# A change to a kernel

A Trainium2 kernel in raw Bass. Each change is traced through the code before it is run; then its result is given, and at the end why.

## The inputs

From the reference program:

~~~python
D_MODEL = 1024
BATCH = 1
SEQ = 128
DEPTH = 2
DEC_BATCH = 1
DEC_SEQ = 128
PAST_LEN = 128
GRID_W = 64
BLOCK = 128
WINDOW = 128
ROPE_BASE = 10000.0
A_HEADS = 8
A_KV_HEADS = 2
A_GROUP = A_HEADS // A_KV_HEADS
A_HEAD_DIM = 64
A_SCALE = A_HEAD_DIM ** -0.5
MLA_HEADS = 8
MLA_Q_RANK = 256
MLA_KV_RANK = 128
MLA_NOPE_DIM = 64
MLA_ROPE_DIM = 32
MLA_V_DIM = 64
MLA_SCALE = (MLA_NOPE_DIM + MLA_ROPE_DIM) ** -0.5
A_Q_W = A_HEADS * A_HEAD_DIM
A_KV_W = A_KV_HEADS * A_HEAD_DIM
AB_SPLITS = (A_Q_W, A_Q_W + A_KV_W, A_Q_W + 2 * A_KV_W,
             A_Q_W + 2 * A_KV_W + MLA_Q_RANK,
             A_Q_W + 2 * A_KV_W + MLA_Q_RANK + MLA_KV_RANK)
AB_IN_W = A_Q_W + 2 * A_KV_W + MLA_Q_RANK + MLA_KV_RANK + MLA_ROPE_DIM
AB_OUT_W = A_Q_W + MLA_HEADS * MLA_V_DIM
S5_WIDTH = D_MODEL
S5_GROUP_CH = 16
S5_GROUPS = S5_WIDTH // S5_GROUP_CH
S5_STATE = 64
N_EXPERTS = 64
TOP_K = 6
EXPERT_FF = 128
SHARED_FF = 128
ROUTED_SCALE = 2.5
N_EVEN = (DEPTH + 1) // 2
LN_EPS = 1e-5
~~~

The reference program's inputs, by name, type and shape:

~~~text
x_prompt: float32 [1, 128, 1024]
x_sample: float32 [1, 128, 1024]
c: float32 [1, 1024]
cache_attn_k: float32 [1, 1, 128, 2, 64]
cache_attn_v: float32 [1, 1, 128, 2, 64]
cache_mla_ckv: float32 [1, 1, 128, 128]
cache_mla_krope: float32 [1, 1, 128, 32]
state_ssm: float32 [1, 1, 2, 2, 64, 64]
c_ctx: float32 [1024]
ada_w: float32 [2, 1024, 6144]
ada_b: float32 [2, 6144]
ln_mix_g: float32 [2, 1024]
ln_mix_b: float32 [2, 1024]
ln_ffn_g: float32 [2, 1024]
ln_ffn_b: float32 [2, 1024]
w_in_ab: float32 [1, 1024, 1184]
attn_sink: float32 [1, 8]
mla_q_norm: float32 [1, 256]
mla_kv_norm: float32 [1, 128]
mla_w_uq: float32 [1, 256, 768]
mla_w_ukv: float32 [1, 128, 1024]
w_out_ab: float32 [1, 1024, 1024]
w_in_c: float32 [1, 1024, 1024]
s5_lam_re: float32 [1, 2, 64, 64]
s5_lam_im: float32 [1, 2, 64, 64]
s5_log_dt: float32 [1, 2, 64]
s5_b_re: float32 [1, 2, 64, 64, 16]
s5_b_im: float32 [1, 2, 64, 64, 16]
s5_c_re: float32 [1, 2, 64, 16, 64]
s5_c_im: float32 [1, 2, 64, 16, 64]
s5_d: float32 [1, 1024]
w_out_c: float32 [1, 1024, 2048]
router_w: float32 [2, 1024, 64]
router_bias: float32 [2, 64]
exp_w_gate: float32 [2, 64, 1024, 128]
exp_w_up: float32 [2, 64, 1024, 128]
exp_w_down: float32 [2, 64, 128, 1024]
sh_w_gate: float32 [2, 1024, 128]
sh_w_up: float32 [2, 1024, 128]
sh_w_down: float32 [2, 128, 1024]
~~~

## The kernel

This version passes the check below. Parts that the changes do not touch are left out, as marked.

~~~python
import math
from contextlib import ExitStack
import numpy as np
import concourse.bass as bass
from concourse import mybir
F32 = mybir.dt.float32
F32R = mybir.dt.float32r
U32 = mybir.dt.uint32
ALU = mybir.AluOpType
ACT = mybir.ActivationFunctionType
AX_X = mybir.AxisListType.X
P = 128
D = 1024
KD = D // P
TOK = 128
REQ = 2
# ... lines 17 to 29 left out
NE, TOPK, FF = 64, 6, 128
# ... lines 31 to 34 left out
SLOT = 3 * KD * FF
SIDE = 8
GRID_W, ROPE_BASE = 64, 10000.0
G5, C5, P5 = 64, 16, 64
CH = 8
NC5 = TOK // CH
CC = CH * C5
RJ = REQ * NC5
NAT = G5 // 4
PFW = 140
def wait(eng, sem, value):
    if not isinstance(value, int) or value > 0:
        eng.wait_ge(sem, value)
# ... lines 48 to 94 left out
def build(nc, t, outs):
# ... lines 96 to 98 left out
    with top:
# ... lines 100 to 102 left out
        def sem(name):
            layer_sems.append(nc.alloc_semaphore(name=name))
            return layer_sems[-1]
        def lasting_sem(name):
            return nc.alloc_semaphore(name=name)
        PS = top.enter_context(nc.psum_tensor("PS", [P, 8, 512], F32))
# ... lines 109 to 114 left out
        raw = [sb(f"raw{i}", [P, SLOT]) for i in range(RING)]
# ... lines 116 to 120 left out
        et_d = nc.dram_tensor("s5_into_state", [P, NAT, 1024], F32, kind="Internal").ap()
        f_d = nc.dram_tensor("s5_from_state", [P, NAT, 1024], F32, kind="Internal").ap()
        kt_d = nc.dram_tensor("s5_inside_taps", [C5, 4, 15, NAT * C5], F32, kind="Internal").ap()
# ... lines 124 to 172 left out
        def part_gate(sp, w, landed, tile=None):
# ... lines 174 to 176 left out
        class Modulate:
            def __init__(self, name, s, scope, columns_ready=None, channel=lambda k: slice(k, D, KD), hl=None):
                self.s = s
                self.HT = sb(name + "_HT", [P, KD, REQ * TOK], F32, scope)
                hl = sb(name + "_HThl", [P, 2, KD, REQ * TOK], F32R, scope) if hl is None else hl
# ... lines 182 to 188 stand in the diff
                for r in range(REQ):
                    for half in range(2):
                        for i in range(4):
                            k = half * 4 + i
                            mm = pe.transpose(PS[:, 2 * r + half, i * P:(i + 1) * P], X[:, r, self.channel(k)], ident)
# ... lines 194 to 215 stand in the diff
            pe.matmul(out, ah, bh, start=start, stop=False, skip_group_check=True)
            pe.matmul(out, ah, bl, start=False, stop=False, skip_group_check=True)
            return pe.matmul(out, al, bh, start=False, stop=stop, skip_group_check=True)
        class Norm:
            def __init__(self, name, l, ffn, banks, out_ready, scope, g_ap, b_ap, tmp=None, gb=None, gate=None):
# ... lines 221 to 238 left out
            def vector(self, dve):
                def gated(r):
                    self.out_ready(dve, r)
                    for n in range(2):
                        at = slice(n * 512, n * 512 + 512)
# ... lines 244 to 270 left out
            def scalar(self, act):
                act.wait_ge(s_eps, 1)
                act_step(act, act.activation(self.rs[:, 0, 3:4], eps[:, 0:1], ACT.Sqrt))
                for r in range(REQ):
                    act.wait_ge(self.var, r + 1)
                    act.activation(self.rs[:, r, 0:1], self.mv[:, r, 1:2], ACT.Sqrt, bias=eps[:, 0:1]).then_inc(self.std, 1)
                    if r == 0:
                        act.wait_ge(self.coef, 1)
                        act.activation(self.tmp[:, r, :], self.tmp[:, r, :], ACT.Identity, bias=self.rs[:, r, 2:3],
                                       scale=self.rs[:, r, 1:2]).then_inc(self.unit, 1)
# ... lines 281 to 287 left out
        class Project:
            def __init__(self, name, w, width, count, bank, lh, ll, scope, evac):
                self.name, self.width, self.count, self.bank, self.lh, self.ll, self.evac = name, width, count, bank, lh, ll, evac
                self.view = w.rearrange("(p k) n -> p k n", k=KD)
                self.wh = [sb(f"{name}_wh{i}", [P, KD, width], F32R, scope) for i in range(2)]
                self.wl = [sb(f"{name}_wl{i}", [P, KD, width], F32R, scope) for i in range(2)]
                self.landed = [sem(f"{name}_landed{i}") for i in range(RING)]
                self.hi, self.lo = sem(name + "_high"), sem(name + "_low")
                self.mm = sem(name + "_multiplied")
                self.ready = [sem(f"{name}_out{r}") for r in range(REQ)]
            def raw(self, b):
                return raw[b % RING][:, 0:KD * self.width].rearrange("p (k n) -> p k n", k=KD)
# ... lines 300 to 305 stand in the diff
                for b in range(RING, self.count):
                    sp.wait_ge(self.lo, b - RING + 1)
                    self.load(sp, b)
# ... lines 309 to 316 stand in the diff
            def scalar(self, act, first=0):
                for b in range(first, self.count + 1):
                    if b < self.count:
                        self.high(act, b)
                        self.act_between(act, b)
                    if b and self.evac:
                        act.wait_ge(self.mm, 2 * b - 1)
                        self.evac(act, b - 1, 0).then_inc(self.ready[0], 1)
            def vector(self, dve, first=0):
                for b in range(first, self.count + 1):
                    if b < self.count:
                        self.low(dve, b)
                        self.dve_between(dve, b)
                    if b and self.evac:
                        dve.wait_ge(self.mm, 2 * b)
                        self.evac(dve, b - 1, 1).then_inc(self.ready[1], 1)
# ... lines 333 to 341 stand in the diff
                                self.pe_half(pe, b, r)
                            mm = three(pe, out, self.lh[:, k, at], self.ll[:, k, at], self.wh[b % 2][:, k, :], self.wl[b % 2][:, k, :],
                                       start=(n == 0), stop=(n == KD - 1))
                        mm.then_inc(self.mm, 1)
        class Turn:
            def __init__(self, name, src, oh, ol):
                self.src, self.oh, self.ol = src, oh, ol
                self.turned, self.hi, self.lo = sem(name + "_turned"), sem(name + "_high"), sem(name + "_low")
# ... lines 350 to 356 left out
            def scalar(self, act):
                for q in range(4):
                    act.wait_ge(self.turned, q + 1)
                    act.activation(self.oh[:, q % 2 * 4:q % 2 * 4 + 4, q // 2 * TOK:q // 2 * TOK + TOK],
                                   PS[:, q, :].rearrange("p (k t) -> p k t", k=4), ACT.Copy).then_inc(self.hi, 1)
            def vector(self, dve):
                for q in range(4):
                    dve.wait_ge(self.hi, q + 1)
                    at = (slice(None), slice(q % 2 * 4, q % 2 * 4 + 4), slice(q // 2 * TOK, q // 2 * TOK + TOK))
                    dve.tensor_tensor(self.ol[at], PS[:, q, :].rearrange("p (k t) -> p k t", k=4), self.oh[at].bitcast(F32),
                                      ALU.subtract).then_inc(self.lo, 1)
        class Attend:
            def __init__(self, name, QT, KT, V, dim, scale, sink, merged, at, bufs):
                self.n, self.QT, self.KT, self.V, self.dim, self.scale, self.sink, self.merged, self.at = \
                    name, QT, KT, V, dim, scale, sink, merged, at
                self.Pb, self.PT = bufs
                self.st = sb(name + "_softmax", [P, 8, REQ, H], F32, mix_scope[0])
                self.scores, self.maxed = sem(name + "_scores"), sem(name + "_negmax")
                self.probs, self.tot, self.es = sem(name + "_probs"), sem(name + "_rowsums"), sem(name + "_sink_exp")
                self.pturn, self.pt = sem(name + "_probs_turned"), [sem(f"{name}_probsT{i}") for i in range(2)]
                self.pv, self.done = sem(name + "_values"), sem(name + "_merged")
# ... lines 378 to 446 left out
            def scalar(self, act):
                st = self.st
                for r in range(REQ):
                    act.wait_ge(self.maxed, r + 1)
                    for h in range(H):
                        w = TOK * (1 + r)
                        base = h * TOK if r == 0 else H * TOK + 2 * h * TOK
                        act.activation(self.Pb[:, base:base + w], self.sbank(r)[:, h, :], ACT.Exp, bias=st[:, 1, r, h:h + 1],
                                       scale=self.scale, accum_out=st[:, 4, r, h:h + 1]).then_inc(self.probs, 1)
                    if self.sink is not None:
                        act.activation(st[:, 5, r, :], st[:, 3, r, :], ACT.Exp).then_inc(self.es, 1)
                for c in (0, 2, 4):
                    act.wait_ge(self.pturn, c + 1)
                    bank = [6, 7, 0, 1, 2, 3][c]
                    act.activation(self.PT[:, 4 * c * P:4 * (c + 1) * P], PS[:, bank, :], ACT.Copy).then_inc(self.pt[0], 1)
# ... lines 462 to 495 left out
            def scalar(self, act):
                S = self.S
                act.wait_ge(self.landed, 32)
                act.activation(S(0), self.par[:, 2, :], ACT.Exp).then_inc(self.waves, 1)
                act.wait_ge(self.made, 1)
                act.activation(S(5), S(3), ACT.Exp).then_inc(self.waves, 1)
                act.activation(S(6), S(3), ACT.Exp, scale=-1.0).then_inc(self.waves, 1)
                act.wait_ge(self.made, 2)
                act.activation(S(7), S(10), ACT.Sin).then_inc(self.waves, 1)
                act.activation(S(8), S(14), ACT.Sin).then_inc(self.waves, 1)
# ... lines 506 to 654 left out
        def mixer0(project_in, project_out_holder):
# ... lines 656 to 659 left out
            with ExitStack() as scope:
                columns0 = sem("mix0_columns_ready")
# ... lines 662 to 668 stand in the diff
                c_landed, c_zero = sem("conditioning_landed"), sem("conditioning_zeroed")
                b_zero, b_landed = sem("mix0_bias_zeroed"), sem("mix0_bias_landed")
                w_landed, w_used = [sem(f"mix0_slice_landed{j}") for j in range(RING)], sem("mix0_slices_used")
                rows_ready, turned = sem("mix0_rows_ready"), sem("mix0_columns_turned")
                w_view = t["ada_w"][0].rearrange("(p k) n -> p k n", k=KD)
                s5 = S5Tables(scope, mod, project_in)
                def mix0_slice(sp, k):
                    sp.dma_start(raw[k % RING][:, 0:2 * D], w_view[:, k, 0:2 * D]).then_inc(w_landed[k % RING], 16)
                with nc.Block() as block:
# ... lines 678 to 715 left out
                    def _(pe):
# ... lines 717 to 730 left out
                                           start=True, stop=True)
# ... lines 732 to 738 stand in the diff
                    def _(act):
# ... lines 740 to 746 left out
                        act.wait_ge(pr.p.ready[0], pr.p.count)
# ... lines 748 to 770 left out
            with ExitStack() as scope:
# ... lines 772 to 774 left out
                QT = sb("QT", [QK, REQ, H, TOK], F32, scope)
                KT = sb("KT", [QK, H, 3, TOK], F32, scope)
# ... lines 777 to 1087 left out
            def __init__(self, name, w, width, count, bank, lh, ll, evac, landed=None):
                self.name, self.width, self.count, self.bank, self.lh, self.ll, self.evac = name, width, count, bank, lh, ll, evac
                self.view = w.rearrange("(p k) n -> p k n", k=KD)
                self.landed = landed or [sem(f"{name}_landed{i}") for i in range(RING)]
                self.hi, self.lo = sem(name + "_high"), sem(name + "_low")
                self.mm = sem(name + "_multiplied")
                self.ready = [sem(f"{name}_out{r}") for r in range(REQ)]
# ... lines 1095 to 1098 left out
        class SideParts:
            def __init__(self, scope):
                self.ring = sb("side_slices", [P, RING, D], F32, scope)
                self.bias = sb("side_bias", [P, 256], F32, scope)
                self.rows = sb("side_rows", [P, 256], F32, scope)
# ... lines 1104 to 1142 left out
            def vector(self, dve, i):
                n, step = divmod(i - FIRST - SIDE, SIDE)
                w = W_SIDE + n
                if 0 <= n < N_SIDE and step == 0:
                    dve.wait_ge(part_used, SIDE * (w + 1))
                    dve.wait_ge(part_bias_landed, 32 * (w + 1))
                    dve.wait_ge(part_stored, 32 * w)
                    part_rows(dve, w, self.rows, 2, self.bias).then_inc(part_ready, 1)
# ... lines 1151 to 1154 left out
                part_product(pe, 2, y, self.ring[:, y % RING, :]).then_inc(part_used, 1)
# ... lines 1156 to 1175 stand in the diff
                self.kt_step, self.kt_done, self.kt_stored = sem("s5_centre_step"), sem("s5_taps_done"), sem("s5_taps_stored")
            def halves(self, i):
                f = i - self.FIRST_F
                return [f] if 0 <= f < 32 else []
# ... lines 1180 to 1186 stand in the diff
            def load_f(self, sp, m):
# ... lines 1188 to 1191 left out
                sp.dma_start(self.B0, t["s5_b0"][:, m, :]).then_inc(self.b_in, 16)
# ... lines 1193 to 1210 stand in the diff
                    if f % 2:
# ... lines 1212 to 1233 left out
            def gpsimd(self, pool):
# ... lines 1235 to 1242 left out
                pool.tensor_tensor(centre, centre, self.KT.rearrange("p (a c) -> p a c", c=C5), ALU.add).then_inc(self.kt_done, 1)
            def ready(self, dve):
                dve.memset(self.TM[:, 0:1], 0.0).then_inc(self.k_out, 1)
            def taps_out(self, dve, m):
                dve.wait_ge(self.k_mm, m + 1)
                dve.tensor_copy(self.taps[:, :, m, :], PS[:, 3, 0:P].rearrange("p (s c) -> p s c", s=CH)).then_inc(self.k_out, 1)
            def head(self, dve, i):
                m, odd = divmod(i - self.FIRST_F - 3, 2)
# ... lines 1251 to 1259 stand in the diff
                rr, ri = [self.RT[b][:, :, i, :].unsqueeze(2).to_broadcast([P, 2, 2, P]) for i in range(2)]
                dve.tensor_tensor(out, self.BT[b], rr, ALU.mult)
                dve_step(dve, dve.tensor_tensor(tm, self.BT[b][:, :, ::-1, :], ri, ALU.mult))
                dve.tensor_tensor(out[:, :, 0, :], out[:, :, 0, :], tm[:, :, 0, :], ALU.subtract)
                dve.tensor_tensor(out[:, :, 1, :], out[:, :, 1, :], tm[:, :, 1, :], ALU.add).then_inc(self.e_built, 1)
# ... lines 1265 to 1292 left out
            def vector(self, dve, i):
                for e in self.pieces(i):
                    self.into_state(dve, e)
                for f in self.halves(i):
                    self.from_state(dve, f)
# ... lines 1298 to 1305 left out
        class Moe:
            def __init__(self, l):
                self.l = l
                n = f"moe{l}_"
                self.landed = [sem(f"{n}weights_landed{i}") for i in range(RING)]
            def load_weights(self, sp, it, j):
# ... lines 1312 to 1316 left out
                for i in range(2):
                    sp.dma_start(raw[j][:, i * D:(i + 1) * D], src[i].rearrange("(p k) f -> p (k f)", k=KD)).then_inc(self.landed[j], 16)
                sp.dma_start(raw[j][:, 2 * D:3 * D], src[2]).then_inc(self.landed[j], 16)
            def run(self, prefetch, final):
# ... lines 1321 to 1329 left out
                GRPS = (NE - RING) // RING
# ... lines 1331 to 1337 stand in the diff
                    dl = [sb(f"{n}down_l{i}", [P, D], F32R, scope) for i in range(2)]
                    gb = [sb(f"{n}gate_b{i}", [P, REQ * TOK], F32, scope) for i in range(RING)]
                    sg = [sb(f"{n}silu{i}", [P, REQ * TOK], F32, scope) for i in range(2)]
                    pr = [sb(f"{n}prod{i}", [P, REQ * TOK], F32, scope) for i in range(2)]
# ... lines 1342 to 1344 left out
                    rw = sb(n + "router", [P, KD, NE], F32, scope)
                    rwh = sb(n + "router_h", [P, KD, NE], F32R, scope)
                    rwl = sb(n + "router_l", [P, KD, NE], F32R, scope)
# ... lines 1348 to 1369 left out
                    def split_up_high(act, it, j):
                        act.wait_ge(self.landed[j], it * 48 + 48)
                        wait(act, s["up_multiplied"], it * RING + j - 1)
                        act.activation(uh[j % 2][:, :, :, :].rearrange("p a k f -> p (a k f)"), raw[j][:, 0:2 * D], ACT.Copy).then_inc(s["up_high"], 1)
# ... lines 1374 to 1378 left out
                    def split_up_low(dve, it, j):
                        dve.wait_ge(s["up_high"], it * RING + j + 1)
                        dve.tensor_tensor(ul[j % 2][:, :, :, :].rearrange("p a k f -> p (a k f)"), raw[j][:, 0:2 * D],
                                          uh[j % 2][:, :, :, :].rearrange("p a k f -> p (a k f)").bitcast(F32), ALU.subtract).then_inc(s["up_low"], 1)
                    def split_down_low(dve, it, j):
                        dve.wait_ge(s["down_high"], it * RING + j + 1)
                        dve.tensor_tensor(dl[j % 2][:, :], raw[j][:, 2 * D:3 * D], dh[j % 2][:, :].bitcast(F32), ALU.subtract).then_inc(s["down_low"], 1)
                    with nc.Block() as block:
                        @block.sync
                        def _(sp):
                            sp.dma_start(rw[:, :, :], t["router_w"][l].rearrange("(p k) e -> p k e", k=KD)).then_inc(s["router_landed"], 16)
                            sp.dma_start(rb[:, :], t["router_bias"][l:l + 1, :].partition_broadcast(P)).then_inc(s["router_landed"], 16)
                            norm.sync(sp)
                            if side:
                                side.first(sp)
# ... lines 1394 to 1399 stand in the diff
                            def load(it, j):
                                i = it * RING + j
                                if i >= RING:
# ... lines 1403 to 1405 left out
                                    wait(sp, s["gated"], i - RING)
# ... lines 1407 to 1412 left out
                            for n in range(1, RING + 1):
                                if prefetch:
                                    sp.wait_ge(s["down_low"], NE - RING + n + 1)
# ... lines 1416 to 1423 left out
                            if final:
# ... lines 1425 to 1427 left out
# ... lines 1428 to 1437 stand in the diff
                            act.activation(scT[:, :], PS[0:NE, 2, 0:REQ * TOK], ACT.Sigmoid).then_inc(s["router_scores"], 1)
                            def item(it, j, first=False, last=False):
# ... lines 1440 to 1443 left out
                                wait(act, s["product"], i - 1)
# ... lines 1445 to 1450 left out
                            act.activation(gT[:, :], PS[0:NE, 2, 0:REQ * TOK], ACT.Copy).then_inc(s["gatesT"], 1)
# ... lines 1452 to 1459 left out
                        def _(pool):
                            if side:
                                s5.gpsimd(pool)
                            norm.gpsimd(pool)
                        @block.vector
                        def _(dve):
# ... lines 1466 to 1475 stand in the diff
                            dve_step(dve, dve.tensor_tensor(sel[:, :, :], sc[:, :, :], rb[:, :].unsqueeze(1).to_broadcast([P, REQ, NE]), ALU.add))
# ... lines 1477 to 1491 left out
                            def item(it, j, last=False, shared=False):
# ... lines 1493 to 1511 left out
                                dve.tensor_tensor(hl[b][:, :], hg[b][:, :], hh[b][:, :].bitcast(F32), ALU.subtract).then_inc(s["hidden_low"], 1)
                                if not last:
                                    split_down_low(dve, *following(it, j))
                            for i in range(NE + 1):
# ... lines 1516 to 1518 left out
                                item(i // RING, i % RING, shared=(i == 0), last=(i == NE))
                                if side:
                                    s5.vector(dve, i)
                            norm.vector(dve)
# ... lines 1523 to 1533 stand in the diff
                                for r in range(REQ):
                                    mm = pe.transpose(PS[:, 3, r * NE:(r + 1) * NE], scT[:, r * TOK:(r + 1) * TOK], ident[0:NE, 0:NE])
                                mm.then_inc(s["scores_turned"], 1)
                            def up(i, b, between=None):
                                pe.wait_ge(s["up_low"], i + 1)
                                wait(pe, s["product"], i - 1)
# ... lines 1540 to 1546 left out
                            def down(i, b, first=False, last=False):
                                pe.wait_ge(s["hidden_low"], i + 1)
                                pe.wait_ge(s["down_low"], i + 1)
                                for r in range(REQ):
                                    at = slice(r * TOK, r * TOK + TOK)
# ... lines 1552 to 1603 left out
        def run_layer1():
            with ExitStack() as scope:
                w_in = LateProject("w_in_c", t["w_in_c"][0], 256, 4, lambda b, r: PS[:, (2 * b + r) % 8, 0:256], None, None, None, w_in_c_landed)
# ... lines 1607 to 1614 left out
                mod = Modulate("mix1_mod", 0, scope, columns_ready=(mix1_columns, 64), hl=hl)
                V = sb("s5_rows", [P, 2048], F32, scope)
                MF = sb("s5_inside", [P, 3 * 2048], F32, scope)
# ... lines 1618 to 1623 left out
                HS = sb("s5_end", [P, P], F32, scope)
                HSt = sb("s5_end_t", [P, P], F32, scope)
# ... lines 1626 to 1632 stand in the diff
                u_rows = mod.HT[:, :, :].rearrange("p k t -> p (k t)").rearrange("p (r d) -> p r d", r=REQ)
                Gf = mod.HT
                V2 = Ur[:, :, :, :].rearrange("p a q x -> p (a q x)").rearrange("p (s x) -> p s x", s=CH)
# ... lines 1636 to 1646 left out
                def inside_matrix(a, q):
                    home = V[:, :] if q == 3 else MF[:, 2048 * q:2048 * q + 2048]
# ... lines 1649 to 1654 left out
                m_landed, sc_landed = [sem(f"s5_inside_landed{i}") for i in range(2)], sem("s5_scan_tables_landed")
                v_landed = [sem(f"s5_rows_landed{b}") for b in range(4)]
                u_mm, u_ready, ur_ready = sem("s5_u_turned"), sem("s5_u_ready"), sem("s5_u_reversed_ready")
                z_mm, zr_ready = sem("s5_z_multiplied"), [sem("s5_z_rows_act"), sem("s5_z_rows_dve")]
# ... lines 1659 to 1663 left out
                sigm, glu = sem("gate_sigmoid"), sem("glu_ready")
# ... lines 1665 to 1670 stand in the diff
                    return copy(Z[:, :, 32 * h:32 * h + 32].rearrange("p j x -> p x j"), PS[:, z_bank(h), :].rearrange("p (x j) -> p x j", j=NC5))
                def y_rows(copy, b):
                    return copy(V2[:, :, 64 * b:64 * b + 64].rearrange("n s (a c) -> n a s c", a=4),
                                PS[:, b, :].rearrange("n (a s c) -> n a s c", a=4, s=CH))
                with nc.Block() as block:
                    @block.sync
                    def _(sp):
# ... lines 1678 to 1680 left out
                        sp.dma_start(N1[:, :].rearrange("p (a x) -> p a x", a=4), et_d[:, 12:16, :]).then_inc(et_tail, 16)
                        def into(j):
                            sp.wait_ge(w_in.lo, j + 1)
                            sp.dma_start(raw[j][:, 0:2048].rearrange("p (a x) -> p a x", a=2), et_d[:, 3 * j + 1:3 * j + 3, :]).then_inc(et_landed[j], 16)
                        def rows(b):
                            for r in range(REQ):
# ... lines 1687 to 1692 stand in the diff
                        into(2)
                        rows(1)
# ... lines 1695 to 1712 stand in the diff
# ... lines 1713 to 1719 left out
                        for j in range(RING):
                            sp.wait_ge(w_out.lo, 5 + j)
                            moes[1].load_weights(sp, 0, j)
# ... lines 1723 to 1729 stand in the diff
                                pe.wait_ge(w_in.ready[b], 1)
                            else:
                                pe.wait_ge(w_in.ready[b - 2], 2)
# ... lines 1733 to 1735 left out
                            mm.then_inc(u_mm, 1)
# ... lines 1737 to 1771 left out
                        for a in range(NAT):
# ... lines 1773 to 1775 left out
                            for i in range(2):
                                for q in range(4):
                                    at = ((a * 2 + i) * 4 + q) * RJ
# ... lines 1779 to 1791 left out
                        w_out.tensor(pe)
# ... lines 1793 to 1804 stand in the diff
                            act.wait_ge(z_mm, h + 1)
# ... lines 1806 to 1813 left out
                        for j in range(NC5):
                            src = sc[:, 512:768] if j == 0 else X5[:, j % 2, :]
                            wait(act, x_ready, j)
# ... lines 1817 to 1825 left out
                        for half in range(2):
                            act.wait_ge(yt_mm, half + 1)
                            turned = PS[:, 4 + 2 * half:6 + 2 * half, :].rearrange("p b (s q n) -> p (b s) q n", s=4, q=4)
# ... lines 1829 to 1840 left out
                        norm.gpsimd(pool)
# ... lines 1842 to 1854 stand in the diff
                            dve.wait_ge(z_mm, h + 1)
# ... lines 1856 to 1862 left out
                        grid = lambda ap: ap.rearrange("p (a i x) -> p a i x", a=NAT, i=2)
                        for j in range(NC5):
# ... lines 1865 to 1873 left out
                            else:
                                first = A.rearrange("p (a i q r) -> p a i q r", a=NAT, i=2, q=4)[:, :, :, :, 0]
                                turned = HS[:, :].rearrange("p (i q a) -> p a i q", i=2, q=4)
# ... lines 1877 to 1886 left out
                        for half in range(2):
                            dve.wait_ge(gelu, 4 * half + 4)
                            at = slice(half, KD, 2)
# ... lines 1890 to 1939 left out
~~~

## The check

Each version is built for the chip and then run in the instruction-level simulator with its race detector on. The run must end, and the outputs must be finite and agree with the reference within bounds. A version can fail by a data race, a semaphore race, a deadlock, NaN or inf, wrong values, a read of memory that it has not written, or a refusal by the build. The simulator fills memory that was never written with NaN and refuses most reads of bytes that still belong to an earlier tile.

## Change 1, to the kernel above

~~~diff
--- before.py
+++ after.py
@@ -182,7 +182,7 @@
                 self.h, self.l = hl[:, 0, :, :], hl[:, 1, :, :]
                 self.turned = sem(name + "_turned")
                 self.mod = [sem(f"{name}_modulated{r}") for r in range(REQ)]
-                self.hi = sem(name + "_high")
+                self.hi = [sem(f"{name}_high{r}") for r in range(REQ)]
                 self.lo = sem(name + "_low")
                 self.columns_ready, self.channel = columns_ready, channel
             def tensor(self, pe):
@@ -194,22 +194,26 @@
                         mm.then_inc(self.turned, 1)
             def scalar(self, act):
                 act.wait_ge(*self.columns_ready)
-                act.wait_ge(self.turned, 2)
                 for k in range(KD):
+                    if k % 4 == 0:
+                        act.wait_ge(self.turned, k // 4 + 1)
                     act.activation(self.HT[:, k, 0:TOK], PS[:, k // 4, k % 4 * P:k % 4 * P + P], ACT.Identity,
                                    bias=COL[:, self.s, 0, k:k + 1], scale=COL[:, self.s + 1, 0, k:k + 1]).then_inc(self.mod[0], 1)
                 act.wait_ge(self.mod[0], KD)
-                act.activation(self.h[:, :, 0:TOK], self.HT[:, :, 0:TOK], ACT.Copy).then_inc(self.hi, 1)
-                act.wait_ge(self.mod[1], KD)
-                act.activation(self.h[:, :, TOK:], self.HT[:, :, TOK:], ACT.Copy).then_inc(self.hi, 1)
-            def vector(self, dve):
+                act.activation(self.h[:, :, 0:TOK], self.HT[:, :, 0:TOK], ACT.Copy).then_inc(self.hi[0], 1)
+            def vector(self, dve, between=None):
                 dve.wait_ge(*self.columns_ready)
-                dve.wait_ge(self.turned, 4)
                 for k in range(KD):
+                    if k % 4 == 0:
+                        dve.wait_ge(self.turned, k // 4 + 3)
                     dve.tensor_scalar(self.HT[:, k, TOK:], PS[:, 2 + k // 4, k % 4 * P:k % 4 * P + P],
                                       COL[:, self.s + 1, 1, k:k + 1], COL[:, self.s, 1, k:k + 1], ALU.mult, ALU.add).then_inc(self.mod[1], 1)
+                dve.wait_ge(self.mod[1], KD)
+                dve.tensor_copy(self.h[:, :, TOK:], self.HT[:, :, TOK:]).then_inc(self.hi[1], 1)
+                if between:
+                    between()
                 for r in range(REQ):
-                    dve.wait_ge(self.hi, r + 1)
+                    dve.wait_ge(self.hi[r], 1)
                     at = slice(r * TOK, (r + 1) * TOK)
                     dve.tensor_tensor(self.l[:, :, at], self.HT[:, :, at], self.h[:, :, at].bitcast(F32), ALU.subtract).then_inc(self.lo, 1)
         def three(pe, out, ah, al, bh, bl, start, stop):
@@ -300,6 +304,8 @@
             def load(self, sp, b):
                 sp.dma_start(self.raw(b), self.view[:, :, b * self.width:(b + 1) * self.width]).then_inc(self.landed[b % RING], 16)
             act_between = dve_between = pe_before = lambda self, eng, b: None
+            fresh = None
+            half_hi = half_lo = None
             order = tuple(range(KD))
             pe_half = lambda self, pe, b, r: None
             def sync(self, sp):
@@ -309,8 +315,20 @@
             def high(self, act, b):
                 act.wait_ge(self.landed[b % RING], 16 * (b // RING + 1))
                 wait(act, self.mm, 2 * (b - 1))
+                if b == 0 and self.half_hi:
+                    act.activation(self.wh[0][:, 0:KD // 2, :], self.raw(0)[:, 0:KD // 2, :], ACT.Copy).then_inc(self.half_hi, 1)
+                    act.activation(self.wh[0][:, KD // 2:, :], self.raw(0)[:, KD // 2:, :], ACT.Copy).then_inc(self.hi, 1)
+                    return
                 act.activation(self.wh[b % 2][:, :, :], self.raw(b), ACT.Copy).then_inc(self.hi, 1)
             def low(self, dve, b):
+                if b == 0 and self.half_hi:
+                    dve.wait_ge(self.half_hi, 1)
+                    dve.tensor_tensor(self.wl[0][:, 0:KD // 2, :], self.raw(0)[:, 0:KD // 2, :], self.wh[0][:, 0:KD // 2, :].bitcast(F32),
+                                      ALU.subtract).then_inc(self.half_lo, 1)
+                    dve.wait_ge(self.hi, 1)
+                    dve.tensor_tensor(self.wl[0][:, KD // 2:, :], self.raw(0)[:, KD // 2:, :], self.wh[0][:, KD // 2:, :].bitcast(F32),
+                                      ALU.subtract).then_inc(self.lo, 1)
+                    return
                 dve.wait_ge(self.hi, b + 1)
                 dve.tensor_tensor(self.wl[b % 2][:, :, :], self.raw(b), self.wh[b % 2][:, :, :].bitcast(F32),
                                   ALU.subtract).then_inc(self.lo, 1)
@@ -333,9 +351,25 @@
             def tensor(self, pe):
                 for b in range(self.count):
                     self.pe_before(pe, b)
-                    pe.wait_ge(self.lo, b + 1)
+                    if b == 0 and self.half_lo:
+                        pe.wait_ge(self.half_lo, 1)
+                    else:
+                        pe.wait_ge(self.lo, b + 1)
                     for r in range(REQ):
                         out = self.bank(b, r)
+                        if b == 0 and self.fresh:
+                            at = slice(r * TOK, r * TOK + TOK)
+                            pe.wait_ge(self.fresh.hi[r], 1)
+                            for k in range(KD):
+                                if r == 0 and k == KD // 2:
+                                    pe.wait_ge(self.lo, 1)
+                                pe.matmul(out, self.lh[:, k, at], self.wh[0][:, k, :], start=(k == 0), stop=False, skip_group_check=True)
+                                pe.matmul(out, self.lh[:, k, at], self.wl[0][:, k, :], start=False, stop=False, skip_group_check=True)
+                            pe.wait_ge(self.fresh.lo, r + 1)
+                            for k in range(KD):
+                                mm = pe.matmul(out, self.ll[:, k, at], self.wh[0][:, k, :], start=False, stop=(k == KD - 1), skip_group_check=True)
+                            mm.then_inc(self.mm, 1)
+                            continue
                         for n, k in enumerate(self.order):
                             at = slice(r * TOK, r * TOK + TOK)
                             if n == KD // 2:
@@ -662,7 +696,8 @@
                 mod = Modulate("mix0_mod", 0, scope, columns_ready=(columns0, 2), channel=lambda k: slice(k * P, k * P + P))
                 pr = project_in
                 pr.alloc(scope)
-                pr.p.lh, pr.p.ll = mod.h, mod.l
+                pr.p.lh, pr.p.ll, pr.p.fresh = mod.h, mod.l, mod
+                pr.p.half_hi, pr.p.half_lo = sem("w_in_ab_first_high"), sem("w_in_ab_first_low")
                 craw = sb("conditioning_raw", [P, REQ, KD], F32, scope)
                 bias0 = sb("mix0_bias", [P, 512], F32, scope)
                 rows0 = sb("mix0_rows", [P, 512], F32, scope)
@@ -732,7 +767,6 @@
                         mm.then_inc(turned, 1)
                         pe.wait_ge(columns0, 2)
                         s5.tensor(pe)
-                        pe.wait_ge(mod.lo, 2)
                         pr.p.pe_before = lambda pe, b: pe.wait_ge(s5.spill, s5.ROWS) if b == 2 else None
                         pr.p.tensor(pe)
                     @block.scalar
@@ -1156,20 +1190,23 @@
         class S5Build:
             FIRST_F, E_AHEAD, F_AHEAD = 31, 4, 5
             E_ITEMS = sorted(list(range(3, 31)) + [10, 14, 18, 26])
-            def __init__(self, scope):
+            def __init__(self, scope, spare):
                 mem = G[:, :, :, :].rearrange("p a r d -> p (a r d)")
                 at = lambda a, n: mem[:, a:a + n]
                 self.TM = at(0, 512)
-                self.RT = [at(512 + 512 * i, 512).rearrange("p (q i x) -> p q i x", q=2, i=2) for i in range(2)]
-                self.BT = [at(1536 + 512 * i, 512).rearrange("p (q i x) -> p q i x", q=2, i=2) for i in range(2)]
-                self.ET = [at(2560 + 512 * i, 512) for i in range(2)]
+                extra = lambda a: spare[:, a:a + 512]
+                grid = lambda x: x.rearrange("p (q i x) -> p q i x", q=2, i=2)
+                self.RT = [grid(at(512, 512)), grid(at(1024, 512)), grid(extra(0))]
+                self.BT = [grid(at(1536, 512)), grid(at(2048, 512)), grid(extra(512))]
+                self.ET = [at(2560, 512), at(3072, 512), extra(1024)]
                 self.FT = [at(512 + 1024 * i, 1024) for i in range(2)]
                 self.B0, self.E0 = at(2560, 256), at(2816, 256)
                 self.CP = [at(3584, 256 + PFW), at(3072, 256 + PFW)]
                 self.KT, self.DD = at(512, 256), at(768, 256)
                 self.taps = sb("s5_taps", [P, CH, NAT, C5], F32, scope)
                 pair = lambda n: [sem(f"s5_{n}{i}") for i in range(2)]
-                self.e_in, self.e_built, self.e_stored = pair("e_inputs"), sem("s5_e_built"), pair("e_stored")
+                three = lambda n: [sem(f"s5_{n}{i}") for i in range(3)]
+                self.e_in, self.e_built, self.e_stored = three("e_inputs"), sem("s5_e_built"), three("e_stored")
                 self.f_in, self.b_in, self.f_built, self.f_stored = pair("f_inputs"), sem("s5_b0_landed"), sem("s5_f_built"), pair("f_stored")
                 self.e0_step, self.k_mm, self.k_out = sem("s5_e0_step"), sem("s5_taps_multiplied"), sem("s5_taps_out")
                 self.kt_zero, self.kt_landed, self.dd_landed = sem("s5_centre_zeroed"), sem("s5_centre_landed"), sem("s5_skip_landed")
@@ -1180,7 +1217,7 @@
             def pieces(self, i):
                 return [e for e in range(32) if self.E_ITEMS[e] == i]
             def load_e(self, sp, e):
-                b = e % 2
+                b = e % 3
                 sp.dma_start(self.BT[b].rearrange("p q i x -> p (q i x)"), t["s5_bt"][:, 512 * e:512 * e + 512]).then_inc(self.e_in[b], 16)
                 rows = rows_d[:, 2 * e:2 * e + 2, :].rearrange("s a x -> s (a x)").unsqueeze(1).to_broadcast([CH, C5, 512])
                 sp.dma_start(self.RT[b].rearrange("p q i x -> p (q i x)"), rows).then_inc(self.e_in[b], 16)
@@ -1193,18 +1230,20 @@
             def first(self, sp):
                 self.load_e(sp, 0)
                 self.load_e(sp, 1)
+            def third(self, sp):
+                self.load_e(sp, 2)
             def sync(self, sp, i):
                 for e in self.pieces(i - self.E_AHEAD):
                     sp.wait_ge(self.e_built, e + 1)
-                    sp.dma_start(et_d[:, e // 2, e % 2 * 512:e % 2 * 512 + 512], self.ET[e % 2]).then_inc(self.e_stored[e % 2], 16)
-                    if e + 2 < 32:
-                        self.load_e(sp, e + 2)
+                    sp.dma_start(et_d[:, e // 2, e % 2 * 512:e % 2 * 512 + 512], self.ET[e % 3]).then_inc(self.e_stored[e % 3], 16)
+                    if e + 3 < 32:
+                        self.load_e(sp, e + 3)
                     if e == 27:
                         self.load_f(sp, 0)
                 done = i - self.F_AHEAD
                 if done == self.FIRST_F:
-                    for b in range(2):
-                        sp.wait_ge(self.e_stored[b], 16 * 16)
+                    for b in range(3):
+                        sp.wait_ge(self.e_stored[b], 16 * ((34 - b) // 3))
                     self.load_b(sp, 0)
                     self.load_f(sp, 1)
                 for f in self.halves(done):
@@ -1251,9 +1290,9 @@
                 if m >= 0 and not odd:
                     self.taps_out(dve, m)
             def into_state(self, dve, e):
-                b = e % 2
-                dve.wait_ge(self.e_in[b], 32 * (e // 2 + 1))
-                wait(dve, self.e_stored[b], 16 * (e // 2))
+                b = e % 3
+                dve.wait_ge(self.e_in[b], 32 * (e // 3 + 1))
+                wait(dve, self.e_stored[b], 16 * (e // 3))
                 wait(dve, self.e_built, e)
                 out = self.ET[b].rearrange("p (q i x) -> p q i x", q=2, i=2)
                 tm = self.TM.rearrange("p (q i x) -> p q i x", q=2, i=2)
@@ -1331,7 +1370,7 @@
                 with ExitStack() as scope:
                     mod = Modulate(n + "mod", 2, scope, columns_ready=((ffn1_columns if l else ffn0_columns), 64))
                     side = None if l else SideParts(scope)
-                    s5 = None if l else S5Build(scope)
+                    s5 = None if l else S5Build(scope, mod.HT[:, :, :].rearrange("p k t -> p (k t)"))
                     uh = [sb(f"{n}up_h{i}", [P, 2, KD, FF], F32R, scope) for i in range(2)]
                     ul = [sb(f"{n}up_l{i}", [P, 2, KD, FF], F32R, scope) for i in range(2)]
                     dh = [sb(f"{n}down_h{i}", [P, D], F32R, scope) for i in range(2)]
@@ -1394,6 +1433,8 @@
                                 s5.first(sp)
                             sp.wait_ge(s["down_low"], 1)
                             self.load_weights(sp, 1, 0)
+                            if side:
+                                s5.third(sp)
                             sp.wait_ge(s["gatesT"], 1)
                             sp.dma_start(gate_rows[l], gT[:, :]).then_inc(s["gates_stored"], 16)
                             sp.wait_ge(s["gates_stored"], 16)
@@ -1428,10 +1469,10 @@
                                 sp.wait_ge(s_out, n_out[0])
                         @block.scalar
                         def _(act):
-                            split_up_high(act, 0, 0)
+                            mod.scalar(act)
                             act.wait_ge(s["router_landed"], 32)
                             act.activation(rwh[:, :, :], rw[:, :, :], ACT.Copy).then_inc(s["router_high"], 1)
-                            mod.scalar(act)
+                            split_up_high(act, 0, 0)
                             split_up_high(act, 0, 1)
                             split_down_high(act, 0, 0)
                             act.wait_ge(s["router_multiplied"], 1)
@@ -1466,10 +1507,11 @@
                             if side:
                                 side.cleared(dve)
                                 s5.ready(dve)
+                            def router_low():
+                                dve.wait_ge(s["router_high"], 1)
+                                dve.tensor_tensor(rwl[:, :, :], rw[:, :, :], rwh[:, :, :].bitcast(F32), ALU.subtract).then_inc(s["router_low"], 1)
+                            mod.vector(dve, router_low)
                             split_up_low(dve, 0, 0)
-                            dve.wait_ge(s["router_high"], 1)
-                            dve.tensor_tensor(rwl[:, :, :], rw[:, :, :], rwh[:, :, :].bitcast(F32), ALU.subtract).then_inc(s["router_low"], 1)
-                            mod.vector(dve)
                             split_up_low(dve, 0, 1)
                             split_down_low(dve, 0, 0)
                             dve.wait_ge(s["scores_turned"], 1)
@@ -1523,11 +1565,18 @@
                         @block.tensor
                         def _(pe):
                             mod.tensor(pe)
-                            pe.wait_ge(mod.lo, 2)
+                            scores = PS[0:NE, 2, 0:REQ * TOK]
+                            pe.wait_ge(s["router_high"], 1)
+                            for r in range(REQ):
+                                pe.wait_ge(mod.hi[r], 1)
+                            for k in range(KD):
+                                pe.matmul(scores, rwh[:, k, :], mod.h[:, k, :], start=(k == 0), stop=False, skip_group_check=True)
                             pe.wait_ge(s["router_low"], 1)
                             for k in range(KD):
-                                mm = three(pe, PS[0:NE, 2, 0:REQ * TOK], rwh[:, k, :], rwl[:, k, :], mod.h[:, k, :], mod.l[:, k, :],
-                                           start=(k == 0), stop=(k == KD - 1))
+                                pe.matmul(scores, rwl[:, k, :], mod.h[:, k, :], start=False, stop=False, skip_group_check=True)
+                            pe.wait_ge(mod.lo, 2)
+                            for k in range(KD):
+                                mm = pe.matmul(scores, rwh[:, k, :], mod.l[:, k, :], start=False, stop=(k == KD - 1), skip_group_check=True)
                             mm.then_inc(s["router_multiplied"], 1)
                             def turn_scores():
                                 pe.wait_ge(s["router_scores"], 1)
@@ -1626,7 +1675,7 @@
                 for pj in (w_in, w_out):
                     pj.wh = [split[:, 2 * i, :, :] for i in range(2)]
                     pj.wl = [split[:, 2 * i + 1, :, :] for i in range(2)]
-                w_in.lh, w_in.ll = mod.h, mod.l
+                w_in.lh, w_in.ll, w_in.fresh = mod.h, mod.l, mod
                 w_out.lh, w_out.ll = mod.h, mod.l
                 Z = scans[:, 0:4096].rearrange("p (j x) -> p j x", j=NC5)
                 XN = scans[:, 4096:8192]
@@ -1665,6 +1714,8 @@
                 def evac(eng, b, r):
                     src = PS[:, (2 * b + r) % 8, 0:256].rearrange("p (a c) -> p c a", c=C5)
                     dst = u_rows[:, r, 256 * b:256 * b + 256].rearrange("p (c a) -> p c a", c=C5)
+                    if b == 0 and r == 0:
+                        eng.wait_ge(mod.lo, 2)
                     return eng.activation(dst, src, ACT.Copy) if r == 0 else eng.tensor_copy(dst, src)
                 w_in.evac = evac
                 def z_columns(copy, h):
@@ -1687,6 +1738,12 @@
                                 lo = b * RJ + r * NC5
                                 sp.wait_ge(w_in.ready[r], b + 1)
                                 sp.dma_start(V[lo:lo + NC5, :].rearrange("p (s x) -> p s x", s=CH), u_rows[:, r, 256 * b:256 * b + 256]).then_inc(v_landed[b], 16)
+                        def inside(n, q):
+                            home = V if n else MF
+                            for s in range(CH):
+                                sp.dma_start(home[s * C5:(s + 1) * C5, :].rearrange("c (q x) -> c q x", x=2048),
+                                             kt_d[:, q, CH - 1 - s:2 * CH - 1 - s, :].rearrange("c q s x -> c q (s x)")).then_inc(m_landed[n], 16)
+                        inside(0, slice(0, 3))
                         into(0)
                         into(1)
                         rows(0)
@@ -1695,18 +1752,10 @@
                         into(3)
                         rows(2)
                         rows(3)
-                        def inside(n, q):
-                            home = V if n else MF
-                            for s in range(CH):
-                                sp.dma_start(home[s * C5:(s + 1) * C5, :].rearrange("c (q x) -> c q x", x=2048),
-                                             kt_d[:, q, CH - 1 - s:2 * CH - 1 - s, :].rearrange("c q s x -> c q (s x)")).then_inc(m_landed[n], 16)
-                        inside(0, slice(0, 3))
-                        sp.wait_ge(u_mm, 4)
+                        sp.wait_ge(z_mm, 8)
                         inside(1, slice(3, 4))
                         for j in range(RING):
-                            sp.wait_ge(z_mm, (3 * j + 2) // 2 + 1)
                             sp.dma_start(raw[j][:, :].rearrange("p (a x) -> p a x", a=3), f_d[:, 3 * j:3 * j + 3, :]).then_inc(f_landed[j], 16)
-                        sp.wait_ge(z_mm, 8)
                         sp.dma_start(N1[:, :].rearrange("p (a x) -> p a x", a=4), f_d[:, 12:16, :]).then_inc(f_landed[4], 16)
                         sp.wait_ge(in_mm, 1)
                         norm.sync(sp)
@@ -1723,7 +1772,6 @@
                     @block.tensor
                     def _(pe):
                         mod.tensor(pe)
-                        pe.wait_ge(mod.lo, 2)
                         def chunks(b):
                             pe.wait_ge(v_landed[b], 32)
                             if b < 2:
@@ -1793,12 +1841,13 @@
                     @block.scalar
                     def _(act):
                         copy = lambda o, i: act.activation(o, i, ACT.Copy)
+                        w_in.high(act, 0)
                         mod.scalar(act)
                         def chunks(b):
                             act.wait_ge(u_mm, b + 1)
                             copy(U[:, :, b, :], PS[:, b, :].rearrange("p (a x) -> p a x", a=NAT)).then_inc(u_ready, 1)
                         w_in.act_between = lambda act, b: chunks(0) if b == 3 else None
-                        w_in.scalar(act)
+                        w_in.scalar(act, 1)
                         for b in range(1, 4):
                             chunks(b)
                         for h in range(0, 8, 2):
@@ -1842,13 +1891,14 @@
                     @block.vector
                     def _(dve):
                         copy = dve.tensor_copy
+                        w_in.low(dve, 0)
                         mod.vector(dve)
                         def chunks(b):
                             dve.wait_ge(u_ready, b + 1)
                             copy(Ur[:, :, b, :].rearrange("p a (r j) -> p a r j", r=REQ),
                                  U[:, :, b, :].rearrange("p a (r j) -> p a r j", r=REQ)[:, :, :, ::-1]).then_inc(ur_ready, 1)
                         w_in.dve_between = lambda dve, b: chunks(0) if b == 3 else None
-                        w_in.vector(dve)
+                        w_in.vector(dve, 1)
                         for b in range(1, 4):
                             chunks(b)
                         for h in range(1, 8, 2):
~~~

### Trace

1. Hunks in order.
- Modulate: `hi` becomes two semaphores. ACT starts each half at its own `turned` count, and DVE writes `h[:, :, TOK:]` and may call `between`.
- Project: class defaults `fresh`, `half_hi`, `half_lo`; `high` and `low` split item 0 into halves; `tensor` gets a separate path for b=0.
- mixer0: sets those fields and drops `pe.wait_ge(mod.lo, 2)`.
- S5Build: three slots, the third in `mod.HT`; counts go from mod 2 to mod 3; `third(sp)` is added.
- Moe: ACT, DVE and PE openings are reordered, and the router product is split in three passes over bank 2.
- Layer 1: `fresh`, a `mod.lo` wait in `evac`, `inside(0)` moved first, `inside(1)` and the f loads behind `z_mm >= 8`, split of item 0 before `mod`, PE's `mod.lo` wait dropped.

2. Modulate counts. PE loops r, then half, into bank `2 * r + half`, so `turned` 1..4 means banks 0..3. ACT at k=0 waits 1 (bank 0), at k=4 waits 2 (bank 1). DVE waits 3 and 4 for banks 2 and 3. While ACT reads bank 0, PE may write 1, 2 or 3: different banks, no collision. DVE's `tensor_copy` of HT follows `dve.wait_ge(self.mod[1], KD)`, so its same-engine read-after-write has the semaphore the Trainium skill's VectorE page asks for. The subtract for r=0 waits `hi[0]` (ACT) and for r=1 `hi[1]` (DVE). The output dtype F32R from DVE is already what `l` gets, in SBUF, so the copy is legal. `lo` still counts r=0 then r=1.

3. Moe opening, looking for a cycle. ACT: `mod.scalar` needs `turned` and the columns; then `router_high`, then the first split. DVE: modulate, `hi[1]`, then `router_low` waits `router_high`, which ACT reaches without DVE. Then `hi[0]`, then `split_up_low` waits `up_high`. No cycle among these three. `rw` is landed for DVE through ACT's wait of 32.

4. Router product. Could PE overwrite bank 2 while DVE still reads its r=1 turn? PE waits `mod.hi[0]` and `mod.hi[1]`, and `hi[1]` follows all eight DVE PSUM reads, so bank 2 is free. Eight matmuls need `rwh`, `h`; the next eight follow `router_low`; the last eight follow `mod.lo` 2. Start is only on k=0 of the first pass, stop on the last; the sum has the same three products. Later `up` products read `mod.l` after the `lo` wait on the same queue.

5. Third slot in HT. `load_e(sp, 2)` overwrites HT columns 0:512 and 512:1024, and ET[2] is 1024:1536, all inside 2048. Who may still read HT? ACT's copy into `h` (covered by DVE's `hi[0]` wait), DVE's own copy into `h` and DVE's subtracts. `third` follows `sp.wait_ge(s["down_low"], 1)`; its increment comes from `split_down_low(dve, 0, 0)`, after `mod.vector` on DVE. DVE is a strict FIFO, but that is not a visibility fence for data. Here it concerns reads finishing before a later DVE instruction completes. `split_down_low` comes after those reads on DVE's strict FIFO, so its completion covers them. PE's transposes read X, not HT. Closed. Whether the left-out Norm construction borrows HT as `tmp` is not printed; its vector part runs after item 64, when `e_stored` has been waited.

6. Slot counts. Prior uses of slot e%3 before e number e//3: e=0,1,2 wait input 32 and no store; e=3 waits 64 on slot 0 and store 16; e=17 (slot 2) waits 192 and 80; e=31 (slot 1) waits 352 and 160. Loads: three up front, then e+3 after `e_built >= e+1`, so RT and BT of that slot are consumed before the overwrite. The last load is e=31, issued at e=28. Final waits: (34-b)//3 is 11, 11, 10, against e=0..30, 1..31 and 2..29: 11, 11, 10. Equal.

7. Overlaps in G. `load_f(sp, 0)` still comes at e==27. Its lines are left out; CP[0] at 3584..3980 lies above ET[1]'s end of 3584. CP[1] and B0 lie on ET[1] and ET[0], loaded after the three `e_stored` waits. FT lies on RT and BT, written from item 31, while pieces end at item 30, and `into_state` waits through `dve_step` after its last reads of RT and BT.

8. Could the sp queue stall DVE? Item 10 has e=7 and e=8; e=8's load comes at sp step 12 after e=5 (item 8) is built. Item 10 needs nothing from DVE beyond that. The previous two-slot version needed e=6. No cycle.

9. Project, b=0. mixer0: ACT increments `half_hi`, then `hi`; DVE writes wl k=0..3 then `half_lo`, and k=4..7 then `lo`. PE waits `half_lo`, `fresh.hi[0]`, runs k=0..3, then at k=4 `lo` 1. wh k=4..7 is covered because `lo` follows `hi`. The ll pass waits `fresh.lo` r+1. `mm` still gets two increments per b. For b=1, `mm` 2 covers both r. The dropped wait of `mod.lo` 2 is thus replaced before b=0 ends.

10. PSUM for that path. Layer 1: b=0 uses bank 0 after `hi[0]` (ACT done with 0 and 1) and bank 1 after `hi[1]`; b=1 uses 2 and 3, after DVE's reads. For mixer0 the bank function is left out. The printed `b == 2` spill wait agrees with banks 4 and 5 for b=2, hence 0 and 1 for b=0.

11. HT as `u_rows` in layer 1. `evac(act, 0, 0)` writes flat 0..1024, which is k=0..3 for both requests. `mm` 1 implies only `lo` 1, so the r=1 subtract may still be reading. The new `eng.wait_ge(mod.lo, 2)` closes that; DVE reaches `lo` 2 without ACT's evac. DVE's own evac writes k=4..7 after its subtracts and after `hi[0]`, hence after ACT's read.

12. Layer 1 split first. ACT `high(0)` waits only landed data; DVE `low(0)` waits `hi` 1; PE's transposes wait on neither. The loops then begin at 1: b=1 does `high(1)` then evac of 0; the last trip b=4 evacs 3. Nothing is split twice.

13. sync in layer 1. `inside(0)` reads kt_d and writes MF before any wait on w_in. MF is its own tile, and `mod` with its hl is made before it, so those cannot be in it; a further view of MF is not printed. The wait for kt_d's stores is not printed, but neither `into` nor `rows`, now behind it, waits on them, so no wait for them was lost in the printed lines. `inside(1)` overwrites V after `z_mm` 8 instead of `u_mm` 4. Whether z_mm 8 orders the last u turn, reading V, depends on z coming after u on PE: z consumes U, copied by `chunks` from `u_mm`, so it does.

14. Could PE need `m_landed[1]` before `z_mm` reaches 8? Those PE lines are left out. The z copies come straight after the chunk copies on ACT and DVE. The raw f loads now wait 8 instead of 1 + (3j+2)//2, which is stricter, and earlier sp entries do not depend on them. No printed line makes a cycle.

15. Weighing. No fault follows from the printed lines. The riskiest new access is ACT's evacuation into HT while DVE forms `l`, closed by `eng.wait_ge(mod.lo, 2)`; next comes the HT slot, closed by the `down_low` wait. The remaining doubt lies in left-out lines: mixer0's banks, S5Tables' use of `mod`, and where PE waits `m_landed[1]`. The forecast is a pass.

Verdict before the run: it passes the check (chance of passing: 77 in 100).

### Result

The version passed the check. It also gave the right result on a Trainium2 chip.

## Why change 1 passed

A near version failed with a data race:

~~~text
RaceCondition: Single-core race (core 0)
WRITE(mix1_mod_HT) without proper synchronization with prior op READ(mix1_mod_HT) which is DVE instruction #979, but this WRITE is only synchronized with DVE instructions through #978.
Prior Instruction I-8264 : DVE TensorTensor wait:S[mix1_mod_high1]>=1 out=[dt.float32r@mix1_mod_HThl_set+2176:[[4096, 128], [256, 8], [1, 128]]] in=[dt.float32@mix1_mod_HT_set+128:[[2048, 128], [256, 8], [1, 128]], dt.float32@mix1_mod_HThl_set+128:[[4096, 128], [256, 8], [1, 128]]] op=AluOpType.subtract  update:S[mix1_mod_low]++1
[cut]
~~~

From that version to this one:

~~~diff
--- before.py
+++ after.py
@@ -1715,4 +1715,6 @@
                     src = PS[:, (2 * b + r) % 8, 0:256].rearrange("p (a c) -> p c a", c=C5)
                     dst = u_rows[:, r, 256 * b:256 * b + 256].rearrange("p (c a) -> p c a", c=C5)
+                    if b == 0 and r == 0:
+                        eng.wait_ge(mod.lo, 2)
                     return eng.activation(dst, src, ACT.Copy) if r == 0 else eng.tensor_copy(dst, src)
                 w_in.evac = evac
~~~

The delicate access is layer 1's first evacuation. `u_rows` is `mod.HT`, and `evac(act, 0, 0)` writes flat columns 0 to 255: all of k=0, both requests. DVE forms the low part from the same bytes.

The change drops PE's `pe.wait_ge(mod.lo, 2)`. On the `fresh` path PE waits `self.fresh.lo` only to 1 for r=0 before `mm` reaches 1, so ACT's `wait_ge(self.mm, 1)` orders it after the r=0 subtract only. The r=1 subtract may still be reading columns 128 to 255.

`eng.wait_ge(mod.lo, 2)` in `evac` closes this. DVE reaches count 2 without that evacuation, so it adds no cycle. DVE's own evacuation needs `mm` 2, hence `lo` 2.

The near version lacks exactly that wait. Its message names DVE #979, a subtract waiting `mix1_mod_high1`, reading `mix1_mod_HT` from +128, with the write ordered only through #978. The writing instruction is not printed, but the code fixes it as ACT's `evac` for b=0, r=0: the two versions differ only there, and every other evacuation waits for `mm` 2 or more, hence `lo` 2. The rule, from the message and the code, is that a compute engine's write must be synchronized with every earlier read of its bytes by another engine.

The trace in hindsight. The forecast was right. Step 11 decided it and found the very wait that separates the two versions.

One false detail there: "writes flat 0..1024, which is k=0..3 for both requests". `evac` writes 256 columns per item, so b=0, r=0 covers flat 0 to 255, which is k=0 for both requests; k=1..3 come with b=1..3. The overlap with the r=1 half remains, so the conclusion stands.

The slot counts of step 6 recount correctly: 192 and 80 at e=17, 352 and 160 at e=31, final 11, 11, 10.

Steps 5, 7, 10, 13 and 14 rested partly on left-out lines: Norm's `tmp`, `load_f`, mixer0's banks, the kt_d stores, and PE's `m_landed` waits. The pass settles these doubts for the checker.

To carry over. When one wait for all parts of a result is split into per-part waits, check each buffer reused behind the old wait: list every remaining reader of the bytes the first writer covers, and see which count its semaphore chain now implies.
